# A change to a kernel

A Trainium2 kernel in raw Bass for eight cores. Each change is traced through the code before it is run; then its result is given, and at the end why.

## The inputs

From the reference program:

~~~python
D_MODEL = 1024
BATCH = 1
SEQ = 256
DEPTH = 4
DEC_BATCH = 1
DEC_SEQ = 512
PAST_LEN = 128
N_MIXERS = 3
N_A = (DEPTH + 2) // 3
N_B = (DEPTH + 1) // 3
N_C = DEPTH // 3
W_TOK = D_MODEL
N_MEM = 256
MEM_HEADS = 4
MEM_HEAD_DIM = 64
W_MEM = MEM_HEADS * MEM_HEAD_DIM
W_BRANCH = W_TOK + W_MEM
CONV_WIDTH = 31
RWKV_HEAD = 64
RWKV_HEADS = W_TOK // RWKV_HEAD
RANK_W = 64
RANK_A = 64
P_B = 3 * W_TOK + RANK_W + RANK_A
NA_HEAD_DIM = 64
NA_HEADS = W_TOK // NA_HEAD_DIM
GRID_W = 64
WIN_R = 8
WIN_C = 16
IN_A = 2 * W_TOK + W_MEM + W_BRANCH
IN_B = P_B + W_MEM + W_BRANCH
IN_C = 3 * W_TOK + W_MEM + W_BRANCH
RMS_EPS = 1e-6
LN_EPS = 1e-5
GN_EPS = 64e-5
DECAY_SCALE = math.exp(-0.5)
NEG_INF = -1e30
kernel_name = "hybrid_conv_rwkv7_natten_encoder"
_drawn_inputs = setup_inputs
def setup_inputs(seed: int = 0) -> dict:
    key = jax.random.key(seed)
    ks = jax.random.split(key, 32)
    f32 = jnp.float32
    def nrm(k, shape, scale):
        return jax.random.normal(k, shape, f32) * scale
    D = D_MODEL
    return {
        "x_prompt": nrm(ks[0], (BATCH, SEQ, D), 1.0),
        "x_sample": nrm(ks[1], (DEC_BATCH, DEC_SEQ, D), 1.0),
        "mem_prompt": nrm(ks[2], (BATCH, N_MEM, D), 1.0),
        "mem_sample": nrm(ks[3], (DEC_BATCH, N_MEM, D), 1.0),
        "pre_norm": 1.0 + nrm(ks[4], (DEPTH, D), 0.02),
        "post_norm": 1.0 + nrm(ks[5], (DEPTH, D), 0.02),
        "mem_norm": 1.0 + nrm(ks[6], (DEPTH, D), 0.02),
        "w_mem_kv": nrm(ks[7], (DEPTH, D, 2 * W_MEM), D ** -0.5),
        "a_w_in": nrm(ks[8], (N_A, D, IN_A), D ** -0.5),
        "a_conv_w": nrm(ks[9], (N_A, CONV_WIDTH, W_TOK), CONV_WIDTH ** -0.5),
        "a_conv_b": nrm(ks[10], (N_A, W_TOK), 0.02),
        "a_ln_g": 1.0 + nrm(ks[11], (N_A, W_TOK), 0.02),
        "a_ln_b": nrm(ks[12], (N_A, W_TOK), 0.02),
        "a_w_out": nrm(ks[13], (N_A, W_BRANCH, D), W_BRANCH ** -0.5),
        "b_w_in": nrm(ks[14], (N_B, D, IN_B), D ** -0.5),
        "b_mu": jax.random.uniform(ks[15], (N_B, 2, P_B), f32),
        "b_w0": nrm(ks[16], (N_B, 2, W_TOK), 0.5),
        "b_w_up": nrm(ks[17], (N_B, 2, RANK_W, W_TOK), 0.5 * RANK_W ** -0.5),
        "b_a0": nrm(ks[18], (N_B, 2, W_TOK), 0.3),
        "b_a_up": nrm(ks[19], (N_B, 2, RANK_A, W_TOK), 0.5 * RANK_A ** -0.5),
        "b_k_k": 0.85 + nrm(ks[20], (N_B, W_TOK), 0.05),
        "b_k_a": 1.0 + nrm(ks[21], (N_B, W_TOK), 0.05),
        "b_r_k": nrm(ks[22], (N_B, RWKV_HEADS, RWKV_HEAD), 0.1),
        "b_ln_g": 1.0 + nrm(ks[23], (N_B, W_TOK), 0.02),
        "b_ln_b": nrm(ks[24], (N_B, W_TOK), 0.02),
        "b_w_out": nrm(ks[25], (N_B, W_BRANCH, D), W_BRANCH ** -0.5),
        "c_w_in": nrm(ks[26], (N_C, D, IN_C), D ** -0.5),
        "c_rpb": nrm(ks[27], (N_C, NA_HEADS, 2 * WIN_R - 1, 2 * WIN_C - 1), 0.1),
        "c_w_out": nrm(ks[28], (N_C, W_BRANCH, D), W_BRANCH ** -0.5),
    }
def setup_inputs(seed=0):
    import zlib
    import numpy as np
    out = dict(_drawn_inputs(seed))
    spreads = {}
    factors = {'mem_norm': 8.0,
     'b_k_k': 21.907,
     'b_ln_g': 3.752,
     'b_ln_b': 7.703,
     'a_ln_g': 3.343,
     'a_ln_b': 4.075,
     'c_rpb': 8.0}
    for name, (base, spread) in spreads.items():
        noise = np.random.default_rng([zlib.crc32(name.encode()), seed]).standard_normal(out[name].shape)
        drawn = base * np.exp(spread * noise) if base else spread * noise
        out[name] = __import__('jax').numpy.asarray(drawn.astype(out[name].dtype))
    for name, factor in factors.items():
        out[name] = (out[name] * factor).astype(out[name].dtype)
    return out
~~~

## The kernel

This version passes the check below. Parts that the changes do not touch are left out, as marked.

~~~python
import math
from contextlib import ExitStack
import concourse.bass as bass
import numpy as np
from concourse import mybir
F32 = mybir.dt.float32
F32R = mybir.dt.float32r
ACT = mybir.ActivationFunctionType
ALU = mybir.AluOpType
AX_X = mybir.AxisListType.X
P = 128
D = 1024
KD = D // P
KB = (D + 256) // P
PART_LAYERS = (1, 2)
PART, REST = KD, KB - KD
N = 512
MEM = 256
# ... lines 19 to 28 left out
L = LOCAL_OUT + 2 * HALO
WINDOWS = max(GROUP_CORES)
QT = L // 2
KINDS = (0, 1, 2, 0)
LAYERS = len(KINDS)
WIDTH = (N, N, L, L)
ROWS = (P, P, QT, QT)
MEM_UNITS = [2 * w // r for w, r in zip(WIDTH, ROWS)]
MEM_FIRST = [sum(MEM_UNITS[:l]) for l in range(LAYERS + 1)]
RMS_EPS, LN_EPS, GN_EPS = 1e-6, 1e-5, 64e-5
DECAY = math.exp(-0.5)
HEAD_SCALE = 64 ** -0.5
C = 64
# ... lines 42 to 45 left out
BPAR = 15
MU, W0, A0, KG, KA, RK, LNG, LNB = 0, 6, 8, 10, 11, 12, 13, 14
APAR = TAPS + 3
NEG = -1e30
RING = 4
AV_AT = 384
def share(total, parts):
    return [total * (n + 1) // parts - total * n // parts for n in range(parts)]
GATES_AHEAD = (5, 0, 2, 4)
# ... lines 55 to 76 stand in the diff
    steps = (8 - GATES_AHEAD[l] - GATES_WITHIN[l] - GATES_BEHIND[l] + 4 * (l == 0)) * KD - FIRST_GAP[l]
    first, *others = share(steps, 2 * u)
# ... lines 79 to 87 stand in the diff
def takes(g):
    out = {"S0": pe_plan(g - 1).get("M3", "").count("p") if g else 0}
    for at, steps in pe_plan(g).items():
        if at in TAKEN_IN:
# ... lines 92 to 99 left out
    for l, kind in enumerate(KINDS):
# ... lines 101 to 119 left out
class Serial:
    def __init__(self, eng):
        self.eng, self.count = eng, {}
    def go(self, sem, ins):
        ins.then_inc(sem, 1)
        self.count[sem.name] = self.count.get(sem.name, 0) + 1
    def do(self, sem, ins):
        self.go(sem, ins)
        self.settle(sem)
    def settle(self, sem):
        self.eng.wait_ge(sem, self.count[sem.name])
def trunk_kernel(nc, x, mem, w_mem, w_a, w_b, w_c, w_out, gains, a_par, b_par, lora_up, bias,
# ... lines 132 to 136 left out
    with ctx:
        def sem(name):
            return ctx.enter_context(nc.semaphore(name))
        def sb(name, *shape, stack=ctx, dtype=F32):
            return stack.enter_context(nc.sbuf_tensor(name, [P, *shape], dtype))
        ps = ctx.enter_context(nc.psum_tensor("ps", [P, 8, 512], F32))
        xn = sb("xn", KD, N)
        ring = sb("ring", RING, KB * P)
        br = sb("br", KB, N)
# ... lines 146 to 151 stand in the diff
        sq = sb("sq", 2, N, stack=region)
        rstd = sb("rstd", N, stack=region)
        memr = sb("memr", KD, MEM, stack=region)
        memn = sb("memn", KD, MEM, stack=region)
# ... lines 156 to 160 left out
        z_out = sb("z_out", KD, N, stack=region)
# ... lines 162 to 207 left out
        xk, sg, cum, dd, kk, ysum, bon, g_tmp = (sb(n, N, stack=wkv) for n in
            ("xk", "sg", "cum", "dd", "kk", "ysum", "bon", "g_tmp"))
        tmp = sg
# ... lines 211 to 219 left out
        spill = nc.dram_tensor("spill", (P, KD, N), F32, kind="Internal").ap()
        const_in, y_out, x_spilled, x_back = (sem(n) for n in ("const_in", "y_out", "x_spilled", "x_back"))
        mem_in, x_in = ([sem(f"{n}{s}") for s in range(QUARTERS)] for n in ("mem_in", "x_in"))
        apar_in, bpar_in, up_in, bias_in, mask_in, keep_in = (sem(n) for n in
# ... lines 224 to 231 stand in the diff
        bm_ready, mem_scaled, mem_back, kv_back = (sem(n) for n in ("bm_ready", "mem_scaled", "mem_back", "kv_back"))
# ... lines 233 to 252 stand in the diff
        def conv_bank(i):
            return 3 if i % 2 == 0 else 7
        taps_before = [8 * sum(t[1] for t in CONV_TAPS[:la]) for la in range(2)]
        adds_before = [8 * sum(t[1] - 1 for t in CONV_TAPS[:la]) for la in range(2)]
        conv_ps_before = [8 * sum(t[2] > 0 for t in CONV_TAPS[:la]) for la in range(2)]
# ... lines 258 to 263 stand in the diff
            return 2 * l + 2
        def branch(k):
# ... lines 266 to 279 left out
        def _(sp):
            quarter = [slice(KD // QUARTERS * n, KD // QUARTERS * (n + 1)) for n in range(QUARTERS)]
            for n, blocks in enumerate(quarter):
                sp.dma_start(memr[:, blocks, :], mem[:, blocks, :]).then_inc(mem_in[n], 16)
                if n == 0:
                    sp.dma_start(square[:, :, :], square_c).then_inc(const_in, 16)
                    sp.dma_start(gain[:, :], gains).then_inc(const_in, 16)
# ... lines 287 to 355 left out
        def _(pe):
# ... lines 357 to 417 left out
            def part_steps(l, done):
                w = WIDTH[l]
                for i in range(8):
                    n = num[l, "part", i, 0]
                    for k in range(PART):
# ... lines 423 to 429 left out
                        if k == PART - 1:
                            ins.then_inc(cols_done, 1)
                        yield
            def rest_tile(l, i):
# ... lines 434 to 439 left out
                for k in range(REST):
                    at = (t * REST + k) * P
# ... lines 442 to 457 stand in the diff
                for i in range(2, 4):
# ... lines 459 to 461 left out
                    for c in range(2):
                        for k in range(KD):
                            ins = mm(ps[:, n % 2, c * P:(c + 1) * P], memn[:, k, c * P:(c + 1) * P],
                                     ring[:, n % RING, k * P:(k + 1) * P], start=k == 0, stop=k == KD - 1)
                            if k == KD - 1 and c == 1:
                                ins.then_inc(cols_done, 1)
# ... lines 468 to 472 left out
            def attention_units(a, first, n, rows, s_mm, turned, v_ready, v_of, fill, gaps):
# ... lines 474 to 479 left out
                for u in range(n):
# ... lines 481 to 490 left out
                    ins.then_inc(tp_done[a], 1)
# ... lines 492 to 496 left out
                    for h in range(2):
                        for c in range(chunks):
                            at = (h * chunks + c) * rows
                            ins = mm(ps[64 * h:64 * h + 64, 5, AV_AT:AV_AT + rows], v_of(u, h, c),
                                     probs_t[:, at:at + rows], start=c == 0, stop=c == chunks - 1)
# ... lines 502 to 508 stand in the diff
                src = x_of(l)[1]
                if kind == 2:
                    for p in range(2):
                        project(l, "pairs", p, 1, xn, N, None if p else (normed, in_norm(l)))
                        values(l, p)
                    pe.wait_ge(picked, 2 * (WINDOWS + 1))
                for i in range(4):
                    project(l, "q", i, 0, src, w, None if i or kind == 2 else (normed, in_norm(l)))
                if kind == 0:
                    la = l // 3
                    def taps(i):
# ... lines 520 to 522 left out
                        pe.wait_ge(glu_done, 9 * la + i + 2)
                        pe.wait_ge(diag_done, diag_before[la] + (i + 1) * pe_taps)
                        if i >= 2:
                            pe.wait_ge(conv_done, 8 * la + i - 1)
# ... lines 527 to 530 left out
                        ins.then_inc(conv_ps, 1)
# ... lines 532 to 546 left out
                if kind == 0:
                    pe.wait_ge(conv_done, 8 * (la + 1))
                    for k in range(KD):
                        ins = mm(ps[:, 2, 0:w], ones, z_out[:, k, 0:w], start=k == 0, stop=k == KD - 1)
                    ins.then_inc(mean_done, 1)
# ... lines 552 to 560 stand in the diff
                tiles = w // rows
                def mem_scores(u):
                    hp, t = u // tiles, u % tiles
                    for h in range(2):
                        r = slice(64 * h, 64 * h + 64)
                        ins = mm(ps[0:rows, score_bank(u) + h, 0:MEM], mq[r, hp, t * rows:(t + 1) * rows], mk[r, hp, :],
# ... lines 567 to 595 left out
                    pe.wait_ge(gated[1], 32)
                elif kind == 1:
# ... lines 598 to 611 stand in the diff
                            yield
                            pe.wait_ge(up_act, q * 4 + 2 * d + 2)
                            pe.wait_ge(bon_in, q * 2 + d + 1)
# ... lines 615 to 628 stand in the diff
                        def heads(out, lhs, rhs_, **kw):
                            for h in range(2):
                                r = slice(64 * h, 64 * h + 64)
                                ins = mm(out[r], lhs[r], rhs_[r], **kw)
                            return ins
                        def each(b, d, lhs, rhs_, sem_):
                            for c in range(QUAD):
                                ins = heads(ps[:, bank(d, b), c * C:(c + 1) * C], lhs[:, d, c, :], rhs_[:, d, c, :],
                                            start=True, stop=True)
                            ins.then_inc(sem_, 1)
# ... lines 639 to 644 left out
                        def pairs(b, d, rows):
# ... lines 646 to 648 left out
                            ins.then_inc(q_pairs, 1)
                        def turn(b, at, d, rows):
                            for c in range(QUAD):
                                for h in range(2):
                                    r = slice(64 * h, 64 * h + 64)
                                    ins = mm(ps[r, bank(d, b), at + c * C:at + (c + 1) * C], tokens(rows, d, c)[r], ident[r, r],
                                             start=True, stop=True)
                            return ins
                        pe.wait_ge(prepared, (p + 1) * PREPARED)
                        for d in range(2):
                            if g:
# ... lines 660 to 668 stand in the diff
                        for d in range(2):
                            if g:
# ... lines 671 to 698 left out
                        for m in range(QUAD):
# ... lines 700 to 723 left out
                            for d in range(2):
# ... lines 725 to 728 left out
                                heads(out, bt[:, d, c, :], unew[:, d, c, :], start=False, stop=True).then_inc(c_s, 1)
# ... lines 730 to 739 left out
                    def later_pairs():
                        for p in range(2, 8):
                            yield from pair_steps(p)
# ... lines 743 to 749 stand in the diff
                        return gap
                    for _ in pair_steps(0):
# ... lines 752 to 756 left out
                    projection = later_pairs()
                    for p in range(8):
                        prepared_ = prepare(p + 1) if p < 7 else iter(())
                        normed_ = group_norm(p - 1) if p else iter(())
# ... lines 761 to 767 left out
                    pe.wait_ge(g_done, 8 * GN_DONE)
# ... lines 769 to 771 left out
                for i in range(8):
                    (rest_tile if l in PART_LAYERS else out_tile)(l, i)
                    if i >= 2:
# ... lines 775 to 785 stand in the diff
            f = nc.scalar.activation
            def take(l, name, i, s, dst, func, **kw):
# ... lines 788 to 790 left out
            def square(q, k, src, w):
                if 8 * q + k >= 2:
                    act.wait_ge(sq_used, 8 * q + k - 1)
                a_.go(sq_ready, f(sq[:, k % 2, 0:w], src[:, k, 0:w], ACT.Square))
            def squares(q, src, w, ready):
                for k in range(KD):
# ... lines 797 to 804 stand in the diff
                    return lambda: take(l, "mem", i, 0, mk[:, i, :], ACT.Copy)
                def values():
# ... lines 807 to 822 left out
            def attention_units(a, first, n, rows, src, turned, after, gaps):
                keys = 512 if a else 256
                def exp(u):
                    act.wait_ge(sc_max[a], first + u + 1)
                    for h in range(2):
                        a_.do(ex_done[a], f(exps[0:rows, u % 2, h * keys:(h + 1) * keys], src(u, h), ACT.Exp,
                                            bias=stat[0:rows, u % 2, h:h + 1], accum_out=stat[0:rows, u % 2, 2 + h:3 + h]))
                exp(0)
                for u in range(n):
# ... lines 832 to 838 left out
                        act.wait_ge(av_done[a], first + u)
# ... lines 840 to 845 stand in the diff
            mean_root(in_norm(0), N)
            memory(0)
            for l in range(LAYERS):
                kind, w, rows = KINDS[l], WIDTH[l], ROWS[l]
# ... lines 850 to 863 left out
                if kind == 0:
                    la = l // 3
                    first_tap, count, pe_taps = CONV_TAPS[la]
                    act.wait_ge(apar_in, 16 * (la + 1))
                    def tap_products(i, which):
                        act.wait_ge(glu_done, 9 * la + i + 2)
# ... lines 870 to 876 left out
                    for i in range(8):
# ... lines 878 to 882 left out
                        act.wait_ge(glu_done, 9 * la + i + 1)
# ... lines 884 to 902 left out
                if kind == 0:
                    for k in range(KD):
                        act.wait_ge(centred, 8 * la + k + 1)
                        if k >= 2:
# ... lines 907 to 914 stand in the diff
                        a_.do(l_silu, f(z_out[:, k, 0:w], z_out[:, k, 0:w], ACT.Silu, scale=apar[:, b + 1:b + 2],
                                        bias=apar[:, b + 2:b + 3]))
                attention_units(0, MEM_FIRST[l], MEM_UNITS[l], rows,
# ... lines 918 to 927 left out
                elif kind == 1:
# ... lines 929 to 936 left out
                    def prepare(q):
                        now = q % 2
                        for d in range(2):
                            if d or q:
                                act.wait_ge(kk_done, q * 2 + d)
# ... lines 942 to 948 left out
                            act.wait_ge(kk_raw, q * 2 + d + 1)
                            a_.go(kk_sq, f(tmp[:, :], kk[:, :], ACT.Square))
                            a_.go(decays, f(dd[:, :], cum[:, :], ACT.Exp, scale=-DECAY))
# ... lines 952 to 966 stand in the diff
                        def flat(buf, d):
# ... lines 968 to 1061 left out
        def _(pool):
# ... lines 1063 to 1073 left out
            for l in range(LAYERS):
# ... lines 1075 to 1100 left out
                elif KINDS[l] == 1:
# ... lines 1102 to 1111 left out
                    def prepare(q):
                        now = q % 2
                        def par(c):
                            return bpar[:, q * BPAR + c:q * BPAR + c + 1]
                        for d in range(2):
# ... lines 1117 to 1120 left out
                            if d or q:
                                pool.wait_ge(prepared, q * PREPARED + 1 if d else q * PREPARED)
# ... lines 1123 to 1128 left out
                            pool.wait_ge(summed, q * 2 + d + 1)
                            g_.do(less, nc.gpsimd.tensor_tensor(dx[:, now, d, :], cum[:, :], sg[:, :], ALU.subtract))
# ... lines 1131 to 1137 stand in the diff
                                                                  one_minus_ka[:, q:q + 1], ALU.mult, ALU.add))
                            yield
                    def work(p, qn, steps):
# ... lines 1141 to 1161 left out
                    pool.wait_ge(g_done, 8 * GN_DONE)
# ... lines 1163 to 1172 left out
        def _(dve):
            v_ = Serial(dve)
# ... lines 1175 to 1193 stand in the diff
                def heads(buf, u):
                    return buf[0:rows, u % 2, 0:2 * keys].rearrange("p (h k) -> p h k", h=2)
                def top(u):
                    dve.wait_ge(sc_done[a], first + u + 1)
                    src = ps[0:rows, score_bank(u):score_bank(u) + 2, 0:keys]
                    if bias_of:
                        v_.do(sc_biased[a], ve.tensor_tensor(heads(scores, u), src, bias_of(u), ALU.add))
                        src = heads(scores, u)
# ... lines 1202 to 1218 left out
            def pick_window():
                for src, dst in ((xT, loc_x), (xn, loc_n)):
                    v_.do(picked, ve.memset(dst[:, :, :], 0.0))
                    for c in range(WINDOWS):
                        at = c * LOCAL_OUT - HALO
# ... lines 1224 to 1231 stand in the diff
                x_now, out_now = x_of(l)
                if kind == 0:
                    la = l // 3
                    dve.wait_ge(apar_in, 16 * (la + 1))
                    own, count, pe_taps = CONV_TAPS[la]
                    v_.do(glu_done, ve.memset(z_pad[:, :, :], 0.0))
                    def add_others(i):
                        dst = z_out[:, i, 0:w]
                        dve.wait_ge(tap_added, adds_before[la] + (i + 1) * (count - 1))
                        last = ve.tensor_tensor(dst, dst, z_pool[:, i % 2, 0:w], ALU.add)
                        if pe_taps:
                            v_.do(pool_sum, last)
                            dve.wait_ge(conv_ps, conv_ps_before[la] + i + 1)
                            last = ve.tensor_tensor(dst, dst, ps[:, conv_bank(i), 0:w], ALU.add)
                        v_.do(conv_done, last)
                    for i in range(8):
# ... lines 1248 to 1252 left out
                        if i >= 2:
                            dve.wait_ge(tap_ready, taps_before[la] + (i - 1) * count)
                            if pe_taps:
                                dve.wait_ge(conv_ps, conv_ps_before[la] + i - 1)
# ... lines 1257 to 1269 left out
                    add_others(7)
                    dve.wait_ge(mean_done, la + 1)
# ... lines 1272 to 1281 stand in the diff
                tiles = w // rows
                def mem_gate(u):
                    hp, t = u // tiles, u % tiles
                    dst = br[:, KD + hp, t * rows:(t + 1) * rows]
                    v_.go(gated[0], ve.tensor_tensor(dst, dst, ps[:, 5, AV_AT:AV_AT + rows], ALU.mult))
                attention_units(0, MEM_FIRST[l], MEM_UNITS[l], rows, None, mem_gate)
                if kind == 0:
# ... lines 1289 to 1293 left out
                    for k in range(KD):
                        dve.wait_ge(l_silu, 8 * la + k + 1)
# ... lines 1296 to 1315 left out
                elif kind == 1:
# ... lines 1317 to 1324 left out
                    def par(p, c):
                        return bpar[:, p * BPAR + c:p * BPAR + c + 1]
                    def prepare(q):
                        now = q % 2
                        for d in range(2):
# ... lines 1330 to 1346 left out
                            dve.wait_ge(ke_raw, q * 2 + d + 1)
# ... lines 1348 to 1350 left out
                            dve.wait_ge(bon_ps, q * 2 + d + 1)
                            if d == 0:
                                v_.do(bon_done, ve.tensor_tensor(bonus[:, now, :], xv_, ps[:, 4, :], ALU.mult))
                            else:
# ... lines 1355 to 1366 stand in the diff
                            v_.go(prepared, ve.tensor_tensor(ke_, ke_, cum[:, :], ALU.mult))
                            v_.go(prepared, ve.tensor_tensor(xr_, xr_, dd[:, :], ALU.mult))
# ... lines 1369 to 1376 left out
                    def group_norm(p):
# ... lines 1378 to 1392 stand in the diff
                        dst = br[:, p, :]
                        if p >= 8 - GATES_LATE[l]:
# ... lines 1395 to 1471 left out
                if l in PART_LAYERS:
                    dve.wait_ge(cols_taken, num[l, "part", 7, 0] + 1)
                    for i in range(8):
# ... lines 1475 to 1480 left out
                        ve.tensor_tensor(out, out, ps[:, 2 + t, 0:w], ALU.add).then_inc(rest_added(l, i)[0], 1)
                if l == 1:
# ... lines 1483 to 1489 stand in the diff
                norm(out_norm(l), w, residual, (keep[:, :], keep[:, :], keep_here[:, :], None)[l])
                if l == 1:
                    norm(in_norm(2), N, scale_by(2, xT, xn, N))
# ... lines 1493 to 1535 left out
    at = np.arange(L) + c * LOCAL_OUT - HALO
# ... lines 1537 to 1542 left out
    bias = rpb.reshape(8, 2, 15, 31)[:, :, dr, dc].reshape(8, 2, 2, QT, N).transpose(0, 3, 2, 1, 4)
# ... lines 1544 to 1556 left out
    par = []
    for j in range(2):
        rows = np.concatenate([a["a_conv_w"][j], a["a_conv_b"][j:j + 1], a["a_ln_g"][j:j + 1], a["a_ln_b"][j:j + 1]], 0)
# ... lines 1560 to 1562 left out
    rows = [mu[d, n * D:(n + 1) * D] for d in range(2) for n in range(3)]
    rows += [a["b_w0"][0, 0], a["b_w0"][0, 1], a["b_a0"][0, 0], a["b_a0"][0, 1], a["b_k_k"][0], a["b_k_a"][0],
             a["b_r_k"][0].reshape(-1), a["b_ln_g"][0], a["b_ln_b"][0]]
    rows = np.stack(rows).reshape(BPAR, KD, P).transpose(2, 1, 0).reshape(P, -1)
# ... lines 1567 to 1599 left out
~~~

## The check

Each version is built for the chip and then run in the instruction-level simulator with its race detector on. The run must end, and the outputs must be finite and agree with the reference within bounds. A version can fail by a data race, a semaphore race, a deadlock, NaN or inf, wrong values, a read of memory that it has not written, or a refusal by the build. The simulator fills memory that was never written with NaN and refuses most reads of bytes that still belong to an earlier tile. The race detector takes semaphore waits and drains, with what follows from them, as order. Queue order serves between TensorE's matmuls and transposes, except in the row-tile case below; on another engine it does not order a compute instruction's write after an earlier compute instruction's read, whatever the distance. It also counts as data races, when nothing orders them, two engines on one PSUM bank and 32-partition quadrant, reads included; two matmuls from different row tiles of one tiling mode into one bank and quadrant; and two Pool instructions in which different Q7 cores both read or both write the same 16 partitions, the cores being counted from each operand's start partition. A wait on an engine's compute instruction covers its earlier compute instructions. Most reads of SBUF or PSUM bytes last written under another tensor's name are refused, padding included.

## Change 1, to the kernel above

~~~diff
--- before.py
+++ after.py
@@ -55,22 +55,22 @@
 GATES_WITHIN = (1, 0, 0, 2)
 GATES_BEHIND = (0, 4, 0, 0)
 GATES_LATE = (0, 1, 0, 0)
-BEHIND_STEPS = share((GATES_BEHIND[1] - GATES_LATE[1] + 3) * KD, 6)
-PE_PLAN = ({"S0": "p", "S1": "pg", "A2": "g", "A3": "U", "B1": "p", "B2": "p", "B3": "pp", "B4": "pp", "B5": "p",
-            "R0": "p", "U0": "p", "M0": "B", "M1": "Kp"},
+BEHIND_STEPS = share((GATES_BEHIND[1] - GATES_LATE[1] + 3) * KD, 8)
+PE_PLAN = ({"S0": "p", "S1": "pg", "A2": "g", "A3": "g", "A4": "U", "B1": "p", "B2": "p", "B3": "pp", "B4": "pp", "B5": "p",
+            "R0": "p", "U0": "p", "M1": "BKp", "M2": "W"},
            {"S0": "p", "S1": "pU", "B1": "pp", "B2": "pp", "B3": "pp", "B4": "pB", "B5": "K",
-            "R0": "p", "U0": "p", "M1": "p"})
+            "R0": "p", "U0": "p", "M1": "Wp"})
 LATE_PAIRS = 2
-LATE_PLAN = ({"S0": "pp", "S1": "pg", "A2": "g", "A3": "U", "A4": "p", "B1": "pp", "B2": "p", "B3": "p",
-              "B4": "pp", "B5": "p", "R0": "p", "U0": "p", "M0": "B", "M1": "Kp", "M3": "p"},
+LATE_PLAN = ({"S0": "pp", "S1": "pg", "A2": "g", "A3": "g", "A4": "Up", "B1": "pp", "B2": "p", "B3": "p",
+              "B4": "pp", "B5": "p", "R0": "p", "U0": "p", "M1": "BKp", "M2": "W", "M3": "p"},
              {"S0": "pp", "S1": "pU", "A4": "p", "B1": "pp", "B2": "p", "B3": "pp", "B4": "pB", "B5": "K",
-              "R0": "p", "U0": "p", "M1": "p", "M3": "p"})
-DVE_PLAN = ({"S1": "g", "L2": "g", "L3": "s", "L4": "gs", "L5": "gs", "M0": "g", "M1": "gs", "M2": "gs", "M3": "s"},
-            {"S1": "ss", "L1": "s", "L2": "s", "L3": "s", "L5": "s", "M0": "s", "M1": "s", "M2": "s", "M3": "s"})
-ACT_PLAN = ({"A1": "g", "A3": "gs", "M0": "s", "M3": "s"}, {"S1": "s", "A4": "s", "M1": "s"})
+              "R0": "p", "U0": "p", "M1": "Wp", "M3": "p"})
+DVE_PLAN = ({"S1": "g", "L2": "g", "L3": "g", "L4": "gs", "L5": "gs", "M0": "s", "M1": "ss", "M2": "s", "M3": "s"},
+            {"S1": "s", "L1": "s", "L2": "s", "L3": "s", "L5": "s", "M0": "s", "M1": "s", "M2": "s", "M3": "s"})
+ACT_PLAN = ({"A1": "g", "A2": "g", "A4": "s", "M0": "s", "M1": "s"}, {"S1": "ss", "A4": "s", "M0": "s", "M3": "s"})
 TAKEN_IN = {"S0": "S1", "S1": "A1", "A1": "A2", "B1": "A2", "B2": "A3", "B3": "A4", "A4": "A5", "B4": "A5", "B5": "M0",
-            "R0": "M0", "U0": "M1", "M0": "M1", "M1": "M2", "M2": "M3"}
-POOL_PLAN = ({1: 1, 2: 1, 4: 1, 5: 3}, {2: 1, 3: 1})
+            "R0": "M0", "U0": "M1", "M1": "M2", "M2": "M3"}
+POOL_PLAN = ({1: 1, 2: 1, 5: 4}, {2: 1, 3: 1})
 FIRST_GAP = (10, 0, 0, 8)
 GATE_GAPS = []
 for l, u in enumerate(MEM_UNITS):
@@ -79,9 +79,9 @@
     GATE_GAPS.append([first + FIRST_GAP[l]] + others)
 NA_STEPS = 3 * KD
 NA_GAPS = [5] * 12 + [6] * 12 + [10] * 4 + [9] * 4
-LAST_STEPS = (8, 14)
-PREPARED = 17
-GN_DONE = 5
+LAST_STEPS = (8, 8, 8)
+PREPARED = 15
+GN_DONE = 3
 PAIR_TILES = {0: 2, 1: 3, 2: 3}
 def pe_plan(g):
     return (LATE_PLAN if g // QUADS >= 8 - LATE_PAIRS else PE_PLAN)[g % QUADS]
@@ -146,6 +146,8 @@
         gain = sb("gain", 12 * KD)
         square = sb("square", 3, P)
         pick_c = sb("pick_c", WINDOWS)
+        eps = sb("eps", 3)
+        token_root = sb("token_root", 2, 8)
         ident, ones, bones = square[:, 0, :], square[:, 1, :], square[:, 2, :]
         region = ExitStack()
         xT = sb("xT", KD, N, stack=region)
@@ -224,8 +226,8 @@
             ("apar_in", "bpar_in", "up_in", "bias_in", "mask_in", "keep_in"))
         ring_in = [sem(f"ring_in{s}") for s in range(RING)]
         cols_done, cols_taken = sem("cols_done"), sem("cols_taken")
-        sq_ready, sq_used, ms_taken, root, inverse, scaled, normed, picked = (sem(n) for n in
-            ("sq_ready", "sq_used", "ms_taken", "root", "inverse", "scaled", "normed", "picked"))
+        sq_ready, sq_used, eps_set, root, inverse, spread, kept_done, scaled, normed, picked = (sem(n) for n in
+            ("sq_ready", "sq_used", "eps_set", "root", "inverse", "spread", "kept_done", "scaled", "normed", "picked"))
         sc_done, sc_biased, sc_max, ex_done, p_inv, p_done, tp_done, pt_done, av_done, gated = (
             [sem(f"{n}{a}") for a in range(2)] for n in
             ("sc_done", "sc_biased", "sc_max", "ex_done", "p_inv", "p_done", "tp_done", "pt_done", "av_done", "gated"))
@@ -233,20 +235,20 @@
         glu_done, conv_done, diag_done, conv_ps = (sem(n) for n in ("glu_done", "conv_done", "diag_done", "conv_ps"))
         conv_taps = [sem("conv_even"), sem("conv_odd")]
         tap_ready, tap_added, pool_sum = sem("tap_ready"), sem("tap_added"), sem("pool_sum")
-        mean_done, centred, lsq_ready, lsq_used, l_ms, l_root, l_inv, l_scaled, l_silu, l_gated = (sem(n) for n in
-            ("mean_done", "centred", "lsq_ready", "lsq_used", "l_ms", "l_root", "l_inv", "l_scaled", "l_silu", "l_gated"))
+        mean_done, centred, lsq_ready, lsq_used, l_root, l_inv, l_spread, l_kept, l_scaled, l_silu, l_gated = (sem(n) for n in
+            ("mean_done", "centred", "lsq_ready", "lsq_used", "l_root", "l_inv", "l_spread", "l_kept", "l_scaled", "l_silu", "l_gated"))
         w_zero, lora_mix, lora_shift, lora_act = (sem(n) for n in ("w_zero", "lora_mix", "lora_shift", "lora_act"))
         shifted, mixed, up_done, up_act, summed, less, decays = (sem(n) for n in
             ("shifted", "mixed", "up_done", "up_act", "summed", "less", "decays"))
-        ke_raw, kk_raw, kk_sq, kk_ss, kk_max, kk_root, kk_done, prepared, bon_in, bon_ps, bon_done = (sem(n) for n in
-            ("ke_raw", "kk_raw", "kk_sq", "kk_ss", "kk_max", "kk_root", "kk_done", "prepared", "bon_in", "bon_ps", "bon_done"))
+        ke_raw, kk_raw, kk_sq, kk_ss, kk_root, kk_max, kk_inv, kk_wide, kk_done, prepared, bon_in, bon_ps, bon_done = (sem(n) for n in
+            ("ke_raw", "kk_raw", "kk_sq", "kk_ss", "kk_root", "kk_max", "kk_inv", "kk_wide", "kk_done", "prepared", "bon_in", "bon_ps", "bon_done"))
         q_pairs, q_turn, q_masked, q_turned, q_levels = (sem(n) for n in
             ("q_pairs", "q_turn", "q_masked", "q_turned", "q_levels"))
         i_prod, i_taken, i_next, i_x = (sem(n) for n in ("i_prod", "i_taken", "i_next", "i_x"))
         c_r, c_rt, c_u, c_ut, c_s, c_st, c_y, c_yt, c_aged = (sem(n) for n in
             ("c_r", "c_rt", "c_u", "c_ut", "c_s", "c_st", "c_y", "c_yt", "c_aged"))
-        g_mean, g_centred, g_sq, g_var, g_eps, g_root, g_done = (sem(n) for n in
-            ("g_mean", "g_centred", "g_sq", "g_var", "g_eps", "g_root", "g_done"))
+        g_mean, g_centred, g_sq, g_var, g_root, g_inv, g_wide, g_done = (sem(n) for n in
+            ("g_mean", "g_centred", "g_sq", "g_var", "g_root", "g_inv", "g_wide", "g_done"))
         hi_w, lo_w, hi_br, lo_br = (sem(n) for n in ("hi_w", "lo_w", "hi_br", "lo_br"))
         part_added, rest_done = sem("part_added"), sem("rest_done")
         block = ctx.enter_context(nc.Block())
@@ -258,6 +260,10 @@
         diag_before = [8 * sum(t[2] for t in CONV_TAPS[:la]) for la in range(2)]
         def score_bank(u):
             return 2 if u % 2 == 0 else 6
+        TAKEN, SPREAD = 6, 7
+        def by_token(w):
+            rows = P if w % P == 0 else QT
+            return rows, w // rows
         def in_norm(l):
             return 2 * l + 1
         def out_norm(l):
@@ -442,16 +448,37 @@
                     ins = mm(ps[:, 2 + t, 0:w], ring[:, n % RING, at:at + P], br[:, branch(PART + k), 0:w],
                              start=k == 0, stop=k == REST - 1)
                 ins.then_inc(rest_done if t < 3 else cols_done, 1)
+            def token_sums(bank, src, k):
+                rows, parts = by_token(src.shape[-1])
+                for c in range(parts):
+                    ins = mm(ps[0:rows, bank, c:c + 1], src[:, c * rows:(c + 1) * rows], ones[:, 0:1],
+                             start=k == c == 0, stop=k == KD - 1 and c == parts - 1)
+                return ins
+            def spread_tokens(bank, heads, w, which=0):
+                rows, parts = by_token(w)
+                m = P // heads
+                for c in range(parts):
+                    for h in range(heads):
+                        at = c * heads + h
+                        ins = mm(ps[h * m:(h + 1) * m, bank, c * rows:(c + 1) * rows],
+                                 token_root[0:rows, which, at:at + 1].to_broadcast([rows, m]), ident[0:rows, 0:rows],
+                                 start=True, stop=True)
+                return ins
             def sum_steps(q, w):
                 if q:
-                    pe.wait_ge(ms_taken, q)
+                    pe.wait_ge(root, q)
                 for k in range(KD):
                     pe.wait_ge(sq_ready, 8 * q + k + 1)
-                    mm(ps[:, 6, 0:w], ones, sq[:, k % 2, 0:w], start=k == 0, stop=k == KD - 1).then_inc(sq_used, 1)
+                    token_sums(TAKEN, sq[:, k % 2, 0:w], k).then_inc(sq_used, 1)
                     yield
             def sum_squares(q, w):
                 for _ in sum_steps(q, w):
                     pass
+            def spread_root(q, w):
+                if q:
+                    pe.wait_ge(normed, 8 * q)
+                pe.wait_ge(inverse, q + 1)
+                spread_tokens(SPREAD, 1, w).then_inc(spread, 1)
             def memory_steps(l):
                 for i in range(2):
                     yield from project_steps(l, "mem", i, 0, memn, MEM, None if i else (mem_scaled, l))
@@ -502,7 +529,9 @@
                     ins.then_inc(av_done[a], 1)
             pe.wait_ge(const_in, 48)
             sum_squares(0, MEM)
+            spread_root(0, MEM)
             sum_squares(in_norm(0), N)
+            spread_root(in_norm(0), N)
             memory(0)
             for l in range(LAYERS):
                 kind, w, rows = KINDS[l], WIDTH[l], ROWS[l]
@@ -552,9 +581,13 @@
                     fill(GATES_WITHIN[l] * KD)
                     for k in range(KD):
                         pe.wait_ge(lsq_ready, 8 * la + k + 1)
-                        mm(ps[:, 4, 0:w], ones, sq[:, k % 2, 0:w], start=k == 0, stop=k == KD - 1).then_inc(lsq_used, 1)
+                        token_sums(4, sq[:, k % 2, 0:w], k).then_inc(lsq_used, 1)
+                    pe.wait_ge(l_inv, la + 1)
+                    spread_tokens(2, 1, w).then_inc(l_spread, 1)
                 pe.wait_ge(cols_taken, num[l, "q", 3, 0] + 1)
                 pe.wait_ge(cols_taken, num[l, "mem", 3, 0] + 1)
+                if kind == 0:
+                    pe.wait_ge(l_kept, la + 1)
                 if l == 2:
                     pe.wait_ge(kv_back, 16)
                 mk, mv = memory_of(l)
@@ -598,14 +631,19 @@
                     project(l, "lora", 0, 0, xn, N)
                     def bank(d, n):
                         return 2 + 3 * d + n
+                    def head_sums(bank, src):
+                        for c in range(N // P):
+                            ins = mm(ps[:, bank, 2 * c:2 * c + 2], src[:, c * P:(c + 1) * P], bones[:, 0:P:64],
+                                     start=True, stop=True)
+                        return ins
                     def prepare(q):
                         for d in range(2):
                             pe.wait_ge(up_in, q * 16 + 16)
                             pe.wait_ge(lora_act, 4)
                             if q or d:
-                                pe.wait_ge(kk_max, q * 2 + d)
+                                pe.wait_ge(kk_done, q * 2 + d)
                             if q >= 2 and d == 0:
-                                pe.wait_ge(g_eps, q - 1)
+                                pe.wait_ge(g_done, GN_DONE * (q - 2) + 1)
                             for b in range(2):
                                 r = slice(64 * b, 64 * b + 64)
                                 mm(ps[:, (4, 7)[b], :], up[r, d, :], tw[r, d, :], start=True, stop=True).then_inc(up_done, 1)
@@ -615,14 +653,20 @@
                             mm(ps[:, 4, :], bones, bon[:, :], start=True, stop=True).then_inc(bon_ps, 1)
                             yield
                             pe.wait_ge(kk_sq, q * 2 + d + 1)
-                            mm(ps[:, 7, :], bones, tmp[:, :], start=True, stop=True).then_inc(kk_ss, 1)
+                            head_sums(7, tmp).then_inc(kk_ss, 1)
+                            yield
+                            pe.wait_ge(kk_inv, q * 2 + d + 1)
+                            spread_tokens(7, 2, N).then_inc(kk_wide, 1)
                             yield
                     def group_norm(p):
                         pe.wait_ge(c_yt, p * 4 + 4)
                         mm(ps[:, 4, :], bones, ysum[:, :], start=True, stop=True).then_inc(g_mean, 1)
                         yield
                         pe.wait_ge(g_sq, p + 1)
-                        mm(ps[:, 7, :], bones, g_tmp[:, :], start=True, stop=True).then_inc(g_var, 1)
+                        head_sums(7, g_tmp).then_inc(g_var, 1)
+                        yield
+                        pe.wait_ge(g_inv, p + 1)
+                        spread_tokens(7, 2, N, 1).then_inc(g_wide, 1)
                         yield
                     def work(p, qn, gap):
                         g = p * QUADS + qn
@@ -660,9 +704,9 @@
                                 pe.wait_ge(c_st, 18 * p if qn == 0 else 18 * p + 10)
                             pairs(0, d, av)
                         if qn == 0 or p < 7:
-                            pe.wait_ge(kk_max, 2 * p + 2 + qn)
+                            pe.wait_ge(kk_done, 2 * p + 2 + qn)
                         if p and qn:
-                            pe.wait_ge(g_eps, p)
+                            pe.wait_ge(g_done, GN_DONE * (p - 1) + 1)
                         for d in range(2):
                             turn(2, 0, d, av)
                             turn(2, QUAD * C, d, ke).then_inc(q_turn, 1)
@@ -743,7 +787,7 @@
                         yield from gate_steps(range(8 - GATES_LATE[l], 8))
                         yield from part_steps(l, lambda p: pe.wait_ge(g_done, GN_DONE * (p + 1)))
                     def gaps(g, projection, prepared_, normed_):
-                        steps = {"p": projection, "g": normed_, "U": prepared_, "B": prepared_, "K": prepared_}
+                        steps = {"p": projection, "g": normed_, "U": prepared_, "B": prepared_, "K": prepared_, "W": prepared_}
                         def gap(at):
                             for kind_ in pe_plan(g).get(at, ""):
                                 next(steps[kind_], None)
@@ -775,11 +819,15 @@
                         next(sums)
                 for _ in sums:
                     pass
+                spread_root(out_norm(l), w)
                 if l + 1 < LAYERS:
                     keys_values = filler(memory_steps(l + 2) if l < 2 else iter(()))
                     keys_values(3 * KD)
-                    sum_squares(in_norm(l + 1), WIDTH[l + 1] if l + 1 != 2 else N)
-                    keys_values(KD)
+                    next_w = WIDTH[l + 1] if l + 1 != 2 else N
+                    sum_squares(in_norm(l + 1), next_w)
+                    keys_values(KD // 2)
+                    spread_root(in_norm(l + 1), next_w)
+                    keys_values(KD // 2)
         @block.scalar
         def _(act):
             a_ = Serial(act)
@@ -797,8 +845,9 @@
                     ready(k)
                     square(q, k, src, w)
             def mean_root(q, w):
-                act.wait_ge(ms_taken, q + 1)
-                a_.go(root, f(rstd[:, 0:w], rstd[:, 0:w], ACT.Sqrt))
+                rows, parts = by_token(w)
+                act.wait_ge(sq_used, 8 * q + 8)
+                a_.go(root, f(token_root[0:rows, 0, 0:parts], ps[0:rows, TAKEN, 0:parts], ACT.Sqrt, scale=1.0 / D, bias=eps[0:rows, 0:1]))
             def take_memory(l, i):
                 mk, mv = memory_of(l)
                 if i < 2:
@@ -840,6 +889,7 @@
                     dst, from_ = turned
                     a_.do(pt_done[a], f(dst, from_, ACT.Copy))
                     after(gaps[2 * u + 1])
+            act.wait_ge(eps_set, 3)
             squares(0, memr, MEM, lambda k: act.wait_ge(mem_in[k * QUARTERS // KD], 16))
             mean_root(0, MEM)
             squares(in_norm(0), xT, N, lambda k: act.wait_ge(x_in[k * QUARTERS // KD], 16))
@@ -907,8 +957,8 @@
                             act.wait_ge(lsq_used, 8 * la + k - 1)
                         a_.do(lsq_ready, f(sq[:, k % 2, 0:w], z_out[:, k, 0:w], ACT.Square))
                     after(GATES_WITHIN[l] * KD)
-                    act.wait_ge(l_ms, la + 1)
-                    a_.do(l_root, f(rstd[:, 0:w], rstd[:, 0:w], ACT.Sqrt))
+                    act.wait_ge(lsq_used, 8 * (la + 1))
+                    a_.do(l_root, f(token_root[0:rows, 0, 0:w // rows], ps[0:rows, 4, 0:w // rows], ACT.Sqrt, scale=1.0 / D, bias=eps[0:rows, 1:2]))
                     for k in range(KD):
                         act.wait_ge(l_scaled, 8 * la + k + 1)
                         b = k * APAR + TAPS
@@ -952,15 +1002,16 @@
                             a_.go(decays, f(dx[:, now, d, :], dx[:, now, d, :], ACT.Exp, scale=-DECAY))
                             a_.go(decays, f(cum[:, :], cum[:, :], ACT.Exp, scale=DECAY))
                             yield
-                            act.wait_ge(kk_max, q * 2 + d + 1)
-                            a_.do(kk_root, f(tmp[:, :], tmp[:, :], ACT.Sqrt))
+                            act.wait_ge(kk_ss, q * 2 + d + 1)
+                            a_.do(kk_root, f(token_root[:, 0, :], ps[:, 7, 0:8], ACT.Sqrt))
+                            yield
                             yield
                     def group_norm(p):
                         act.wait_ge(g_centred, p + 1)
                         a_.do(g_sq, f(g_tmp[:, :], ysum[:, :], ACT.Square))
                         yield
-                        act.wait_ge(g_eps, p + 1)
-                        a_.do(g_root, f(g_tmp[:, :], g_tmp[:, :], ACT.Sqrt))
+                        act.wait_ge(g_var, p + 1)
+                        a_.do(g_root, f(token_root[:, 1, :], ps[:, 7, 0:8], ACT.Sqrt, scale=1.0 / 64, bias=eps[:, 2:3]))
                         yield
                     def work(p, qn, gap):
                         g = p * QUADS + qn
@@ -1131,7 +1182,7 @@
                             yield
                             pool.wait_ge(mixed, q * 6 + 3 * d + 2)
                             if d:
-                                pool.wait_ge(prepared, q * PREPARED + 8)
+                                pool.wait_ge(prepared, q * PREPARED + 7)
                             g_.go(kk_raw, nc.gpsimd.tensor_scalar(kk[:, :], xk[:, :], par(KG), None, ALU.mult))
                             pool.wait_ge(up_act, q * 4 + 2 * d + 2)
                             g_.go(ke_raw, nc.gpsimd.tensor_scalar(ke[:, now, d, :], av[:, now, d, :], par(KA),
@@ -1175,19 +1226,19 @@
             ve = nc.vector
             stt = ve.scalar_tensor_tensor
             def norm(q, w, k_op, kept=None):
-                dve.wait_ge(sq_used, 8 * q + 8)
-                v_.do(ms_taken, ve.tensor_scalar(rstd[:, 0:w], ps[:, 6, 0:w], 1.0 / D, RMS_EPS, ALU.mult, ALU.add))
+                rows, parts = by_token(w)
                 dve.wait_ge(root, q + 1)
-                v_.do(inverse, ve.reciprocal(rstd[:, 0:w], rstd[:, 0:w]))
+                v_.go(inverse, ve.reciprocal(token_root[0:rows, 0, 0:parts], token_root[0:rows, 0, 0:parts]))
+                dve.wait_ge(spread, q + 1)
                 if kept is not None:
-                    v_.do(inverse, ve.tensor_tensor(rstd[:, 0:w], rstd[:, 0:w], kept, ALU.mult))
+                    v_.do(kept_done, ve.tensor_tensor(rstd[:, 0:w], ps[:, SPREAD, 0:w], kept, ALU.mult))
                 for k in range(KD):
                     k_op(k)
                 v_.settle(normed)
             def scale_by(row, src, dst, w):
                 def k_op(k):
                     v_.go(normed, stt(dst[:, k, 0:w], src[:, k, 0:w], gain[:, row * KD + k:row * KD + k + 1],
-                                      rstd[:, 0:w], ALU.mult, ALU.mult))
+                                      ps[:, SPREAD, 0:w], ALU.mult, ALU.mult))
                 return k_op
             def attention_units(a, first, n, rows, bias_of, gate):
                 keys = 512 if a else 256
@@ -1224,8 +1275,10 @@
                         a, b = max(at, 0), min(at + L, N)
                         part = dst[:, :, a - at:b - at]
                         v_.do(picked, stt(part, src[:, :, a:b], pick_c[:, c:c + 1], part, ALU.mult, ALU.add))
+            for n, value in enumerate((RMS_EPS, LN_EPS, GN_EPS)):
+                v_.go(eps_set, ve.memset(eps[:, n:n + 1], value))
             dve.wait_ge(const_in, 48)
-            norm(0, MEM, lambda k: v_.go(normed, ve.tensor_tensor(memr[:, k, :], memr[:, k, :], rstd[:, 0:MEM], ALU.mult)))
+            norm(0, MEM, lambda k: v_.go(normed, ve.tensor_tensor(memr[:, k, :], memr[:, k, :], ps[:, SPREAD, 0:MEM], ALU.mult)))
             norm(in_norm(0), N, scale_by(0, xT, xn, N))
             for l in range(LAYERS):
                 kind, w, rows = KINDS[l], WIDTH[l], ROWS[l]
@@ -1272,10 +1325,10 @@
                     for k in range(KD):
                         v = z_out[:, k, 0:w]
                         v_.do(centred, stt(v, ps[:, 2, 0:w], -1.0 / D, v, ALU.mult, ALU.add))
-                    dve.wait_ge(lsq_used, 8 * (la + 1))
-                    v_.do(l_ms, ve.tensor_scalar(rstd[:, 0:w], ps[:, 4, 0:w], 1.0 / D, LN_EPS, ALU.mult, ALU.add))
                     dve.wait_ge(l_root, la + 1)
-                    v_.do(l_inv, ve.reciprocal(rstd[:, 0:w], rstd[:, 0:w]))
+                    v_.go(l_inv, ve.reciprocal(token_root[0:rows, 0, 0:w // rows], token_root[0:rows, 0, 0:w // rows]))
+                    dve.wait_ge(l_spread, la + 1)
+                    v_.do(l_kept, ve.tensor_copy(rstd[:, 0:w], ps[:, 2, 0:w]))
                     for k in range(KD):
                         v_.go(l_scaled, ve.tensor_tensor(z_out[:, k, 0:w], z_out[:, k, 0:w], rstd[:, 0:w], ALU.mult))
                 dve.wait_ge(cols_taken, num[l, "q", 3, 0] + 1)
@@ -1355,12 +1408,13 @@
                                 v_.do(prepared, ve.tensor_tensor(bon[:, :], xv_, ps[:, 4, :], ALU.mult))
                                 v_.do(bon_done, ve.tensor_tensor(bonus[:, now, :], bonus[:, now, :], bon[:, :], ALU.add))
                             yield
-                            dve.wait_ge(kk_ss, q * 2 + d + 1)
-                            v_.go(kk_max, ve.tensor_scalar(tmp[:, :], ps[:, 7, :], 1e-24, None, ALU.max))
-                            yield
                             dve.wait_ge(kk_root, q * 2 + d + 1)
-                            v_.do(prepared, ve.reciprocal(tmp[:, :], tmp[:, :]))
-                            v_.do(kk_done, ve.tensor_tensor(kk[:, :], kk[:, :], tmp[:, :], ALU.mult))
+                            small = token_root[:, 0, :]
+                            v_.do(kk_max, ve.tensor_scalar(small, small, 1e-12, None, ALU.max))
+                            v_.go(kk_inv, ve.reciprocal(small, small))
+                            yield
+                            dve.wait_ge(kk_wide, q * 2 + d + 1)
+                            v_.do(kk_done, ve.tensor_tensor(kk[:, :], kk[:, :], ps[:, 7, :], ALU.mult))
                             yield
                             dve.wait_ge(decays, q * 6 + 3 * d + 3)
                             v_.go(prepared, ve.tensor_tensor(av_, av_, cum[:, :], ALU.mult))
@@ -1378,15 +1432,11 @@
                         dve.wait_ge(g_mean, p + 1)
                         v_.do(g_centred, stt(ysum[:, :], ps[:, 4, :], -1.0 / 64, ysum[:, :], ALU.mult, ALU.add))
                         yield
-                        dve.wait_ge(g_var, p + 1)
-                        v_.go(g_eps, ve.tensor_scalar(g_tmp[:, :], ps[:, 7, :], 1.0 / 64, GN_EPS, ALU.mult, ALU.add))
+                        dve.wait_ge(g_root, p + 1)
+                        v_.go(g_inv, ve.reciprocal(token_root[:, 1, :], token_root[:, 1, :]))
                         yield
-                        dve.wait_ge(g_root, p + 1)
-                        v_.go(g_done, ve.reciprocal(g_tmp[:, 0:N // 2], g_tmp[:, 0:N // 2]))
-                        yield
-                        v_.do(g_done, ve.reciprocal(g_tmp[:, N // 2:N], g_tmp[:, N // 2:N]))
-                        yield
-                        v_.do(g_done, stt(ysum[:, :], ysum[:, :], par(p, LNG), g_tmp[:, :], ALU.mult, ALU.mult))
+                        dve.wait_ge(g_wide, p + 1)
+                        v_.do(g_done, stt(ysum[:, :], ysum[:, :], par(p, LNG), ps[:, 7, :], ALU.mult, ALU.mult))
                         yield
                         v_.do(g_done, stt(ysum[:, :], ysum[:, :], par(p, LNB), bonus[:, p % 2, :], ALU.add, ALU.add))
                         yield
@@ -1483,7 +1533,8 @@
                     dve.wait_ge(x_back, 16)
                 def residual(k):
                     out, res = out_now[:, k, 0:w], x_now[:, k, 0:w]
-                    v_.do(scaled, stt(out, out, gain[:, (4 + l) * KD + k:(4 + l) * KD + k + 1], rstd[:, 0:w], ALU.mult, ALU.mult))
+                    v_.do(scaled, stt(out, out, gain[:, (4 + l) * KD + k:(4 + l) * KD + k + 1],
+                                      rstd[:, 0:w] if l < LAYERS - 1 else ps[:, SPREAD, 0:w], ALU.mult, ALU.mult))
                     v_.go(normed, ve.tensor_tensor(res, res, out, ALU.add))
                 if l < LAYERS - 1:
                     dve.wait_ge(keep_in, (16, 48, 48)[l])
~~~

### Trace

1. Hunks in order.
- Plans: `BEHIND_STEPS` in 8 parts; PE/DVE/ACT/Pool gap plans gain `W` and a third `g`.
- Constants: `LAST_STEPS` three entries, `PREPARED` 17→15, `GN_DONE` 5→3.
- SBUF: `eps` (3 floats) and `token_root` (2×8 floats).
- Semaphores replaced or added: `eps_set, spread, kept_done, l_spread, l_kept, kk_inv, kk_wide, g_inv, g_wide`.
- PE: `token_sums` (bank 6, and 4 for the layer norm), `spread_tokens` (bank 7, or 2), `head_sums` (bank 7), `spread_root`, new waits, and the end-of-layer order.
- ACT: square roots read PSUM and write `token_root`.
- Pool: `prepared` wait +8→+7.
- DVE: small reciprocals, then reads of spread PSUM; `rstd` only where kept.

2. `token_sums` arithmetic. Could column c=1 accumulate on stale data? `start=k == c == 0` is true only for k=0, c=0. With w=512 there are 4 parts of 128. The first matmul clears the bank's bits on its quadrants; c=1..3 at k=0 find clear bits and overwrite; k=1..7 add. The Trainium skill (PSUM page) names exactly this idiom with disjoint columns. Column c, partition t holds the sum for token c·rows+t. At k=7, c=3 the last matmul stops. Closed.

3. `spread_tokens`. The stationary operand is `token_root[0:rows, which, at:at+1]` broadcast to m columns, the moving one is `ident[0:rows, 0:rows]`: output [j,t]=root[t]. Heads=1 gives at=c, matching step 2. Heads=2 gives at=2c+h; `head_sums` writes `2 * c:2 * c + 2` from `bones[:, 0:P:64]`, columns 0 and 64, the head indicators. The indices agree. Each `start=True` clears bits, not data, and nothing accumulates. Off-diagonal products need finite roots: all `rows` are written, and the clamp 1e-12 bounds the kk reciprocal. The two head outputs start at partitions 0 and 64, with the same full row span for K=128. Closed.

4. Shapes for width L. `by_token` uses `QT` unless L is a multiple of 128; the layer norm on ACT uses `ROWS[l]`=QT and w//rows=2. They differ only if L=128. The lines setting L are left out, so that cannot be formed here; no fault is shown.

5. Constants. `eps` is written by three memsets; ACT starts with `act.wait_ge(eps_set, 3)`. The form sqrt(sum/D+eps) equals the old arithmetic, and max(sqrt(s),1e-12) equals sqrt(max(s,1e-24)). PE has `const_in` 48 before `ident`. The DVE operands each have one PSUM tensor. Closed.

6. Norm chain, q=0: ACT squares, PE `sq_used` 8, ACT `root` 1, DVE `inverse` 1, PE `spread` 1, DVE reads bank 7 and `normed` reaches 8. For q=1, PE waits `normed` 8 before overwriting bank 7, and `root` 1 before bank 6. Can ACT overwrite `token_root` before PE has read it? ACT waits `sq_used` 16, and those matmuls come after `spread_root(0)` on PE, whose matmuls complete in order. For the last q=8, `normed` 64 is eight norms of eight. Layers 0..2 use `rstd` guarded by `kept_done`; layer 3 has `kept` None and reads `ps[:, SPREAD]`. Closed.

7. Layer norm. Bank 2 holds the mean, then the spread. PE overwrites it after `l_inv`, which follows `l_root`, all `lsq_ready`, and thus all `centred`, which are the readers of the mean. `l_kept` is awaited before the memory scores reach banks 2/3, and it also covers ACT's bank 4 read. The `rstd` write follows earlier norms through `v_.settle(normed)`. Closed.

8. Counts in kind 1. One `prepared` per d was removed: 17−2=15, and after d=0 there are 7 instead of 8, matching Pool's `q * PREPARED + 7`. `g_done` loses two reciprocals: 5−2=3. Its first increment is now the stt that reads bank 7, so `GN_DONE * (q - 2) + 1` frees bank 7: for q=2 it is 1, for q=7 it is 16, the first increment of norm 5. Closed.

9. Bank 7 in prepare. The up product is read by ACT before `kk_sq`; PE `head_sums` follows `kk_sq`; ACT reads under `kk_ss`; DVE inverts; PE spreads after `kk_inv`; DVE reads and gives `kk_done`. The next U waits `kk_done` 2q+d, which also follows the bonus read of bank 4. Turns write banks 4 and 7 after `kk_done` 2p+2+qn: p=0 gives 2 then 3, p=6 gives 14 then 15. `token_root` half 0 is rewritten after a later `kk_ss`, behind the old spread in PE order; half 1 likewise after `g_var`. Closed.

10. Plan steps. PE prepare yields U, B, K, W per d; the plans hold U/B/K/W in each quad. The PE group norm yields 3, with `g` at S1, A2, A3, before U at A4. The DVE group norm yields centred, inverse, and three outputs if its left-out tail is one step: 5 `g`. ACT consumes 3+5 `s`, against one more empty yield per d than the old 3+3. DVE `s` is 7+9 against 6+10.
Does `kk_done` of d=0 fall in quad 0, where PE's quad 1 turn needs it? The old `kk_max` had to be within the first 6 steps, since the turn waited on it; `kk_done` is one step later, so within 7. Closed.

11. Same-gap dependencies: in quad 0 PE does `BKp` at M1, ACT does `kk_root` at M1 and DVE has `ss` at M1; PE needs `kk_inv` at M2. That runs K → root → inverse → W without returning by itself. Whether each engine's gap sits before work that another needs is in left-out lines. The printed edges show no cycle.

12. Layer end. `keys_values(KD // 2)`, `spread_root`, `keys_values(KD // 2)`. Could ACT wait for the last memory tile before `mean_root(in_norm)`? Then PE would hang at `inverse`. The ACT order is left out. Formerly the squares already preceded that last KD block, which fits the root coming first, but the printed lines do not settle it. `spread_root(out_norm(l))` before the first block needs only sums already issued.

13. Group norm 7: `LAST_STEPS` has three entries for three PE yields, totalling 24 instead of 22. The consumer and that of `BEHIND_STEPS` are left out; no conflict is shown. Removed names `ms_taken`, `l_ms` and `g_eps` have no printed use remaining.

14. Weighing. No printed line gives a race, a stale read or wrong arithmetic. The riskiest new access is the reuse of bank 7 and `token_root` for the spreads outside the layer norm; bank 7 is closed by `pe.wait_ge(normed, 8 * q)` and the `kk_done`/`g_done` waits, and `token_root` by the `sq_used`, `kk_ss` and `g_var` waits with PE's order. The remaining risk is a deadlock from gap placement in steps 11 and 12. The forecast is a pass.

Verdict before the run: it passes the check (chance of passing: 70 in 100).

### Result

The version passed the check. It also gave the right result on a Trainium2 chip.

## Why change 1 passed

A near version failed with a data race:

~~~text
PsumBankConflict: PSUM bank conflict (core 0): DVE READ(ps) and the earlier PE WRITE(ps) both use PSUM bank 2, partitions 0-31, and nothing orders them: the earlier instruction is PE instruction #355 and engine DVE is only synchronized with PE instructions through #354.
Prior Instruction I-935 :  PE Matmult out=[dt.float32@ps_set+1024:[[4096, 128], [1, 256]]] in=[dt.float32@mk_mv_set:[[2048, 64], [1, 256]], dt.float32@mq_set:[[1024, 64], [1, 128]]] start_tensor_calc=True stop_tensor_calc=True tile_size=(64, 128) tile_position=(0, 0) 
[cut]
~~~

From that version to this one:

~~~diff
--- before.py
+++ after.py
@@ -236,6 +236,6 @@
         conv_taps = [sem("conv_even"), sem("conv_odd")]
         tap_ready, tap_added, pool_sum = sem("tap_ready"), sem("tap_added"), sem("pool_sum")
-        mean_done, centred, lsq_ready, lsq_used, l_root, l_inv, l_spread, l_scaled, l_silu, l_gated = (sem(n) for n in
-            ("mean_done", "centred", "lsq_ready", "lsq_used", "l_root", "l_inv", "l_spread", "l_scaled", "l_silu", "l_gated"))
+        mean_done, centred, lsq_ready, lsq_used, l_root, l_inv, l_spread, l_kept, l_scaled, l_silu, l_gated = (sem(n) for n in
+            ("mean_done", "centred", "lsq_ready", "lsq_used", "l_root", "l_inv", "l_spread", "l_kept", "l_scaled", "l_silu", "l_gated"))
         w_zero, lora_mix, lora_shift, lora_act = (sem(n) for n in ("w_zero", "lora_mix", "lora_shift", "lora_act"))
         shifted, mixed, up_done, up_act, summed, less, decays = (sem(n) for n in
@@ -587,4 +587,6 @@
                 pe.wait_ge(cols_taken, num[l, "q", 3, 0] + 1)
                 pe.wait_ge(cols_taken, num[l, "mem", 3, 0] + 1)
+                if kind == 0:
+                    pe.wait_ge(l_kept, la + 1)
                 if l == 2:
                     pe.wait_ge(kv_back, 16)
@@ -1327,6 +1329,7 @@
                     v_.go(l_inv, ve.reciprocal(token_root[0:rows, 0, 0:w // rows], token_root[0:rows, 0, 0:w // rows]))
                     dve.wait_ge(l_spread, la + 1)
+                    v_.do(l_kept, ve.tensor_copy(rstd[:, 0:w], ps[:, 2, 0:w]))
                     for k in range(KD):
-                        v_.go(l_scaled, ve.tensor_tensor(z_out[:, k, 0:w], z_out[:, k, 0:w], ps[:, 2, 0:w], ALU.mult))
+                        v_.go(l_scaled, ve.tensor_tensor(z_out[:, k, 0:w], z_out[:, k, 0:w], rstd[:, 0:w], ALU.mult))
                 dve.wait_ge(cols_taken, num[l, "q", 3, 0] + 1)
                 tiles = w // rows
~~~

The place most likely to break is PSUM bank 2 in the convolution layers. It holds the channel sums that give the mean, then the spread inverse root from `spread_tokens(2, 1, w)`, then the memory scores, since `score_bank(u)` is 2 for even u.

The spread is written after `l_inv`, which follows every `centred` read of the mean. DVE then reads it once, in `v_.do(l_kept, ve.tensor_copy(rstd[:, 0:w], ps[:, 2, 0:w]))`, and scales from `rstd`. PE waits `pe.wait_ge(l_kept, la + 1)` before the scores.

The near version had neither line. Its eight `l_scaled` multiplies read `ps[:, 2, 0:w]` directly, and PE's printed waits before the scores were on `cols_taken`, which do not cover those reads. The message shows a 64-row matmul from `mk_mv_set` and `mq_set` writing bank 2, a memory score, against a DVE read of `ps`. DVE was synchronized only through PE #354 while the write was #355. The DVE instruction is cut, but the printed code leaves only those multiplies: they are DVE's reads of bank 2 between its wait on `l_spread` and its wait on `sc_done` in `top`, and the repair changes nothing else.

The deciding rule comes from the check and the PSUM page: two engines on one bank and quadrant must be ordered, reads included. The page measures the collision on trn2 as an error with wrong data.

The trace in hindsight. The forecast was right. Step 7 decided it: it followed bank 2 from mean to spread to scores and closed it with `l_kept`, the near version's missing wait. Two closures are incomplete. Step 7 says `l_kept` "also covers ACT's bank 4 read", true through `l_root`. Step 9 rests the kk order partly on left-out ACT lines. Step 1 is false in its summary: only the PE plans gain `W` and a third `g`, the DVE plan drops from seven `g` to five, the ACT plan keeps two, and `rstd` is also written in the layer norm by the `l_kept` copy. Nothing later in the trace rests on it, and step 10 counts the plans correctly. Steps 4, 10, 11, 12 and 13 left the size of L, the group norm's tail, gap placement, ACT's order and the plan consumers to left-out lines or a guess. The pass settles in the simulator that none of these deadlocks or races, and the chip run gave the right result too.

To carry over. When a broadcast factor moves from SBUF to a PSUM bank that a later matmul reuses, list every read of it and check that the next writer of that bank waits for the last one, or for a copy that replaces them.
